# A change to a kernel

A Trainium2 kernel in Tile. Each change is traced through the code before it is run; then its result is given, and at the end why.

## The inputs

From the reference program:

~~~python
D_MODEL = 1024
BATCH = 1
SEQ = 256
DEPTH = 2
MEM_LEN = 256
EPS = 1e-6
D_FF = 2816
CONV_WIDTH = 3
CONV_CH = D_MODEL // 2
SWA_HEADS = 8
SWA_KV_HEADS = 2
SWA_HEAD_DIM = 64
WINDOW = 128
MOBA_HEADS = 8
MOBA_KV_HEADS = 4
MOBA_HEAD_DIM = D_MODEL // MOBA_HEADS
MOBA_BLOCK = 256
MOBA_TOPK = 3
MOBA_Q_CHUNK = 16
REL_BUCKETS = 32
REL_MAX_DIST = 128
REL_HEADS = SWA_HEADS
XA_HEADS = 4
XA_HEAD_DIM = 128
XA_W = XA_HEADS * XA_HEAD_DIM
N_EVEN = (DEPTH + 1) // 2
N_ODD = DEPTH // 2
SWA_Q_W = SWA_HEADS * SWA_HEAD_DIM
SWA_KV_W = SWA_KV_HEADS * SWA_HEAD_DIM
EVEN_IN = 3 * CONV_CH + SWA_Q_W + 2 * SWA_KV_W
EVEN_MIX = CONV_CH + SWA_Q_W
MOBA_Q_W = MOBA_HEADS * MOBA_HEAD_DIM
MOBA_KV_W = MOBA_KV_HEADS * MOBA_HEAD_DIM
ODD_IN = MOBA_Q_W + 2 * MOBA_KV_W
kernel_name = 'hybrid_shortconv_swa_moba_macaron'
_drawn_inputs = setup_inputs
def setup_inputs(seed: int = 0) -> dict:
    key = jax.random.key(seed)
    ks = jax.random.split(key, 32)
    f32 = jnp.float32
    def w(k, shape, fan_in):
        return jax.random.normal(k, shape, f32) * fan_in ** -0.5
    def gain(k, shape):
        return 1.0 + 0.02 * jax.random.normal(k, shape, f32)
    return {
        'x': jax.random.normal(ks[0], (BATCH, SEQ, D_MODEL), f32),
        'mem': jax.random.normal(ks[1], (BATCH, MEM_LEN, D_MODEL), f32),
        'ffn1_norm': gain(ks[2], (DEPTH, D_MODEL)),
        'ffn1_w_gate': w(ks[3], (DEPTH, D_MODEL, D_FF), D_MODEL),
        'ffn1_w_up': w(ks[4], (DEPTH, D_MODEL, D_FF), D_MODEL),
        'ffn1_w_down': w(ks[5], (DEPTH, D_FF, D_MODEL), D_FF),
        'mix_norm': gain(ks[6], (DEPTH, D_MODEL)),
        'ev_w_in': w(ks[7], (N_EVEN, D_MODEL, EVEN_IN), D_MODEL),
        'ev_conv_w': w(ks[8], (N_EVEN, CONV_WIDTH, CONV_CH), CONV_WIDTH),
        'ev_sinks': 0.5 * jax.random.normal(ks[9], (N_EVEN, SWA_HEADS), f32),
        'ev_w_out': w(ks[10], (N_EVEN, EVEN_MIX, D_MODEL), EVEN_MIX),
        'od_w_in': w(ks[11], (N_ODD, D_MODEL, ODD_IN), D_MODEL),
        'od_w_out': w(ks[12], (N_ODD, MOBA_Q_W, D_MODEL), MOBA_Q_W),
        'rel_bias': 0.2 * jax.random.normal(ks[13], (REL_BUCKETS, REL_HEADS), f32),
        'xa_norm': gain(ks[14], (DEPTH, D_MODEL)),
        'xa_w_q': w(ks[15], (DEPTH, D_MODEL, XA_W), D_MODEL),
        'xa_w_kv': w(ks[16], (DEPTH, D_MODEL, 2 * XA_W), D_MODEL),
        'xa_w_o': w(ks[17], (DEPTH, XA_W, D_MODEL), XA_W),
        'mem_norm': gain(ks[18], (D_MODEL,)),
        'ffn2_norm': gain(ks[19], (DEPTH, D_MODEL)),
        'ffn2_w_gate': w(ks[20], (DEPTH, D_MODEL, D_FF), D_MODEL),
        'ffn2_w_up': w(ks[21], (DEPTH, D_MODEL, D_FF), D_MODEL),
        'ffn2_w_down': w(ks[22], (DEPTH, D_FF, D_MODEL), D_FF),
        'final_norm': gain(ks[23], (D_MODEL,)),
    }
def setup_inputs(seed=0):
    import zlib
    import numpy as np
    out = dict(_drawn_inputs(seed))
    spreads = {}
    factors = {'ffn1_norm': 4.157,
     'ev_sinks': 5.402,
     'xa_norm': 8.0,
     'mem_norm': 8.0,
     'ffn2_norm': 6.158,
     'final_norm': 2.901}
    for name, (base, spread) in spreads.items():
        noise = np.random.default_rng([zlib.crc32(name.encode()), seed]).standard_normal(out[name].shape)
        drawn = base * np.exp(spread * noise) if base else spread * noise
        out[name] = __import__('jax').numpy.asarray(drawn.astype(out[name].dtype))
    for name, factor in factors.items():
        out[name] = (out[name] * factor).astype(out[name].dtype)
    return out
~~~

## The kernel

This version passes the check below. Parts that the changes do not touch are left out, as marked.

~~~python
import heapq
import math
from collections import deque
from contextlib import ExitStack
from itertools import chain
import numpy as np
import concourse.bacc as bacc
import concourse.bass as bass
import concourse.tile as tile
from concourse import mybir
from concourse.bass_utils import run_bass_kernel_spmd
from concourse.masks import make_identity
F32 = mybir.dt.float32
F32R = mybir.dt.float32r
AF = mybir.ActivationFunctionType
ALU = mybir.AluOpType
AX = mybir.AxisListType
PSUM = bass.MemoryType.PSUM
DRAM = bass.MemoryType.DRAM
P = 128
D = 1024
KT = D // P
S = 256
FF = 2816
FT = FF // P
DEPTH = 2
EPS = 1e-6
NEG = -1e30
BUCKETS = 32
MAX_DIST = 128
WINDOW = 128
WARM = 8
BLK = 8
CHUNK = 16
SIDE = 4
FIRST = KT * SIDE
STEP = S + SIDE * P
NTILES = 4 * (2 * KT * FT + FT * KT) + KT * 18 + KT * KT + KT * 16 + KT * KT + 2 * (KT * 12 + 4 * KT)
NORMS = ["ffn1_norm", "mix_norm", "xa_norm", "ffn2_norm"]
VCOL = {(n, l): (i * DEPTH + l) * KT for i, n in enumerate(NORMS) for l in range(DEPTH)}
VCOL["mem_norm"] = len(NORMS) * DEPTH * KT
VCOL["conv"] = VCOL["mem_norm"] + KT
VCOL["sinks"] = VCOL["conv"] + 3 * 4
NVEC = VCOL["sinks"] + 8
class Stream:
    AHEAD_BLOCKS = 4
    AHEAD_CHUNKS = 3
    BUFS = 5
    def __init__(self, nc, pool, first, src):
        self.nc, self.pool, self.first, self.src = nc, pool, first, src
        self.order = []
        self.raw, self.split = {}, {}
        self.n_loaded = FIRST // BLK
        self.n_split = 0
        self.due = deque()
        self.n_due = 0
        self.fine = False
        self.part = None
        self.ahead = 2
        self.pin = None
    def _raw(self):
        return self.pool.tile([P, CHUNK * P], F32, name="raw", bufs=4)
    def load_first(self, x, xT):
        rows = []
        for k in range(KT):
            if k % 2 == 0:
                t = self.raw[k // 2] = self._raw()
            o = k % 2 * STEP
            if k % 2 == 0 and k > 0:
                self.nc.sync.dma_start(x[:, k:k + 2], xT[:, k:k + 2])
            cuts = (0, S + P, STEP) if k == 0 else (0, STEP) if k == 1 else (S, STEP)
            for i, j in zip(cuts, cuts[1:]):
                (self.nc.scalar if k == 1 else self.nc.sync).dma_start(t[:, o + i:o + j], self.first[k][:, i:j])
            rows.append(t[:, o:o + S] if k < 2 else x[:, k])
        self.nc.sync.dma_start(x[:, :2], xT[:, :2])
        return rows
    def chunk_of(self, b):
        if b * BLK < FIRST:
            return b, (S, STEP + S)
        c, o = divmod(b * BLK - FIRST, CHUNK)
        return FIRST // BLK + c, (o * P, (o + BLK // 2) * P)
    def _load_to(self, n):
        while self.n_loaded < min(n, FIRST // BLK + (NTILES - FIRST) // CHUNK):
            c = self.n_loaded
            t = self.raw[c] = self._raw()
            self.nc.sync.dma_start(t, self.src[c - FIRST // BLK])
            self.n_loaded += 1
    def _due_to(self, n):
        while self.n_due < min(n, NTILES // BLK):
            self.due.append(self.n_due)
            self.n_due += 1
    def begin(self):
        b = self.due.popleft()
        c, (left, right) = self.chunk_of(b)
        self._load_to(c + 1)
        hi = self.pool.tile([P, BLK * P], F32R, name="whi", bufs=self.BUFS)
        lo = self.pool.tile([P, BLK * P], F32R, name="wlo", bufs=self.BUFS)
        self.split[b] = (hi, lo)
        self.split.pop(b - self.BUFS, None)
        self.n_split = b + 1
        return hi, lo, self.raw[c], left, right
    def piece(self, block, i, j):
        hi, lo, raw, left, right = block
        o = left + i * P if i < BLK // 2 else right + (i - BLK // 2) * P
        src, at = raw[:, o:o + (j - i) * P], slice(i * P, j * P)
        for ins in (self.nc.scalar.activation(hi[:, at], src, AF.Copy),
                    self.nc.vector.tensor_tensor(lo[:, at], src, hi[:, at].bitcast(F32), op=ALU.subtract)):
            if self.pin:
                self.pin(ins)
    def step(self):
        if self.part:
            self.piece(self.part, BLK // 2, BLK)
            self.part = None
        elif self.due:
            self.part = self.begin()
            self.piece(self.part, 0, BLK // 2)
    def fill(self):
        if self.part:
            self.step()
        if not self.due:
            return
        block = self.begin()
        cuts = (0, BLK // 2, BLK) if self.fine else (0, BLK)
        for i, j in zip(cuts, cuts[1:]):
            self.piece(block, i, j)
    def flush(self):
        while self.due or self.part:
            self.fill()
    def take(self, name, layer, row, col, n=1, rows=1):
        i = len(self.order)
        for k in range(n):
            at = k % 2 * P
            self.order.append((name, layer, row, col + k * P, 1) if n == 1 else
                              (name, layer, row, col + 2 * at + k // 2, 2) if rows == 1 else
                              (name, layer, row + at, col + k // 2, 2))
        b, o = divmod(i, BLK)
        assert o + n <= BLK and n in (1, 4)
        self._load_to(self.chunk_of(b)[0] + 1 + self.AHEAD_CHUNKS)
        self._due_to(b + 1 + self.ahead)
        while self.n_split <= b:
            self.fill()
        if self.part and self.n_split == b + 1 and o + n > BLK // 2:
            self.step()
        hi, lo = self.split[b]
        return hi[:, o * P:(o + n) * P], lo[:, o * P:(o + n) * P]
class Order:
    def __init__(self):
        self.t = 0.0
        self.tasks = []
        self.n = 0
        self.kept = False
    def after(self, delay, fn, cost):
        heapq.heappush(self.tasks, (self.t + delay, self.n, fn, cost))
        self.n += 1
    def run(self, fillers):
        fillers = deque(fillers)
        while self.tasks or fillers:
            if self.tasks and self.tasks[0][0] <= self.t:
                self._task()
                continue
            ready = fillers[0][0]() if fillers else math.inf
            if ready <= self.t or (fillers and not self.tasks):
                _, fn, cost = fillers.popleft()
                self.t = max(self.t, ready if ready < math.inf else self.t)
                self.t += cost
                fn()
            elif self.tasks and self.tasks[0][0] <= ready:
                self.t = self.tasks[0][0]
                self._task()
            else:
                self.t = ready
    def _task(self):
        _, _, fn, cost = heapq.heappop(self.tasks)
        self.t += cost
        fn()
def always():
    return 0.0
def paired(t):
    return t.rearrange("p (b a) -> p a b", b=2)
def halves(t):
    return t.rearrange("p (b a) -> p b a", b=2)
def unpaired(ps):
    return ps.rearrange("p (a b) -> p b a", b=2)
class Split:
    def __init__(self, t):
        v = t.rearrange("p (b m a) -> p b m a", b=2, m=2)
        self.v, self.hi, self.lo = v, v[:, :, 0], v[:, :, 1]
        self.both = paired(t)
        self.high, self.low = self.both[:, :P], self.both[:, P:]
def build(nc, tc, ctx, a):
    consts = ctx.enter_context(tc.tile_pool(name="consts", bufs=1))
    wpool = ctx.enter_context(tc.tile_pool(name="wpool", bufs=1))
    act = ctx.enter_context(tc.tile_pool(name="act", bufs=1))
    psum = ctx.enter_context(tc.tile_pool(name="psum", bufs=1, space=PSUM))
    dram = ctx.enter_context(tc.tile_pool(name="dram", bufs=1, space=DRAM))
    def acc_tile():
        return psum.tile([P, 512], F32, name="acc", bufs=4)
    def sc_tile():
        return psum.tile([P, 512], F32, name="sc", bufs=2)
    def tr_tile():
        return psum.tile([P, 512], F32, name="tr", bufs=2)
    def w1():
        return act.tile([P, S], F32, name="w1", bufs=8)
    def w2():
        return act.tile([P, 512], F32, name="w2", bufs=6)
    def p2():
        return act.tile([P, 512], F32R, name="p2", bufs=4)
    x = consts.tile([P, KT, S], F32, name="x")
    vecs = consts.tile([P, NVEC], F32, name="vecs")
    warm = consts.tile([P, P], F32, name="warm")
    nc.vector.memset(warm, 0.0)
    ws = Stream(nc, wpool, a["w0"], a["w"])
# ... lines 213 to 215 left out
    ident = consts.tile([P, P], F32, name="ident")
    make_identity(nc, ident)
    ones = consts.tile([P, 1], F32, name="ones")
    nc.gpsimd.memset(ones, 1.0)
    mhalf = consts.tile([P, 2], F32, name="mhalf")
    nc.gpsimd.memset(mhalf, -0.5)
    nc.scalar.activation(act.tile([P, 2], F32, name="ms", bufs=2), warm[:, :2], AF.Silu)
    pt = tr_tile()
    for _ in range(WARM):
        nc.tensor.matmul(pt[:, :P], warm, warm, start=True, stop=True)
    pe = Order()
    def col(key, k):
        c = VCOL[key] + k
        return vecs[:, c:c + 1]
    class Normed:
        pass
    def new_normed(key, name, n_bufs, keep=False):
        n = Normed()
        n.key = key
        n.x = [None] * KT
        n.name, n.n_bufs = name, n_bufs
        n.acc = None
        n.ready = False
        n.waiting = []
        n.keep = keep
        return n
    def normed_tile(n, k, src, stream=None):
        g = col(n.key, k)
        n.x[k] = x2 = Split(act.tile([P, 2 * S], F32R, name=n.name, bufs=n.n_bufs))
        nc.scalar.activation(x2.hi, halves(src), AF.Copy, scale=g)
        nc.vector.scalar_tensor_tensor(x2.lo, halves(src), g, x2.hi.bitcast(F32), op0=ALU.mult, op1=ALU.subtract)
        if stream is not None:
            squares(n, k, stream)
    def keep(ins):
        return tc.keep_in_program_order(ins) if pe.kept else ins
    def squares(n, k, stream, pairs=KT - 2):
        if k < pairs:
            if k % 2 == 0:
                return
            sq = w2()
            keep(nc.scalar.activation(sq, stream[:, k - 1:k + 1].rearrange("p k s -> p (k s)"), AF.Square))
            if k == 1:
                n.acc = sq
            else:
                keep(nc.vector.tensor_tensor(n.acc, n.acc, sq, op=ALU.add))
            if k == pairs - 1:
                two, n.acc = n.acc, act.tile([P, S], F32, name="sqacc", bufs=2)
                keep(nc.vector.tensor_tensor(n.acc, two[:, :S], two[:, S:], op=ALU.add))
        else:
            sq = act.tile([P, S], F32, name="sq", bufs=1)
            nc.scalar.activation(sq, stream[:, k], AF.Square)
            nc.vector.tensor_tensor(n.acc, n.acc, sq, op=ALU.add)
    def norm_scale(n, delay=2300, unpin=False, wide=True, turn=True):
        def sums():
            pt = tr_tile()
            ms = act.tile([P, 2], F32, name="ms", bufs=2)
            for t in range(2):
                part = n.acc[:, t * P:(t + 1) * P]
                if turn:
                    nc.tensor.transpose(pt[:, t * P:(t + 1) * P], part, ident)
                else:
                    keep(nc.tensor.matmul(pt[:, t:t + 1], part, ones, start=True, stop=True))
            if turn:
                nc.vector.tensor_reduce(ms, halves(pt[:, :S]), axis=AX.X, op=ALU.add)
            keep(nc.vector.tensor_scalar(ms, ms if turn else pt[:, :2], 1.0 / D, EPS, op0=ALU.mult, op1=ALU.add))
            n.rcol = act.tile([P, 2], F32, name="rcolm" if n.keep else "rcol", bufs=1 if n.keep else 2)
            nc.gpsimd.tensor_tensor(n.rcol, ms, mhalf, op=ALU.pow)
            pe.after(*((2900 if pe.kept else 2200, spread, 120) if wide else (1400, known, 0)))
        def spread():
            pt = tr_tile()
            for t in range(2):
                keep(nc.tensor.transpose(pt[:, t * P:(t + 1) * P], n.rcol[:, t:t + 1].to_broadcast([P, P]), ident))
            n.rbc = act.tile([P, S], F32, name="rbcm" if n.keep else "rbc", bufs=1 if n.keep else 2)
            keep(nc.scalar.activation(n.rbc, pt[:, :S], AF.Copy))
            known()
        def known():
            n.ready = True
            ws.fine = False
            if unpin:
                ws.pin = None
            if pe.kept:
                pe.kept, ws.ahead = False, ws.AHEAD_BLOCKS
            for fn in n.waiting:
                fn()
            n.waiting = []
        pe.after(delay, sums, 250)
    def when_scaled(n, fn):
        if n.ready:
            fn()
        else:
            n.waiting.append(fn)
    def mm(ps, w, x2, start, stop):
        keep(nc.tensor.matmul(ps, w[0], x2.both, start=start, stop=False))
        keep(nc.tensor.matmul(ps[:, :S], w[1], x2.high, start=False, stop=stop))
    def mm_narrow(ps, w, x2, start, stop):
        nc.tensor.matmul(ps[:, :S], w[0], x2.high, start=start, stop=False)
        nc.tensor.matmul(ps[:, :S], w[0], x2.low, start=False, stop=False)
        nc.tensor.matmul(ps[:, :S], w[1], x2.high, start=False, stop=stop)
    def join(out, ps):
        keep(nc.scalar.activation(halves(out), unpaired(ps[:, S:]), AF.Copy))
        keep(nc.vector.tensor_tensor(halves(out), unpaired(ps[:, :S]), halves(out), op=ALU.add))
        return out
    def group(name, layer, c, n, evac, scaled=True):
        cell = []
        def part(ks):
            def go():
                if ks[0] == 0:
                    cell.append(acc_tile())
                ps = cell[0]
                for k in ks:
                    mm_narrow(ps, ws.take(name, layer, k * P, c), n.x[k], k == 0, k == KT - 1)
                if ks[-1] == KT - 1:
                    src = unpaired(ps[:, :S])
                    if not scaled:
                        evac(src)
                        return
                    if not n.ready:
                        src = halves(w1())
                        nc.scalar.activation(src, unpaired(ps[:, :S]), AF.Copy)
                    when_scaled(n, lambda: evac(src))
            return always, go, len(ks) * 327
        return [part(range(4)), part(range(4, 8))]
    def group_tok(name, layer, c, n, evac):
        ps = []
        def part(ks):
            def go():
                if ks[0] == 0:
                    ps.extend(acc_tile() for _ in range(2))
                for k in ks:
                    wh, wl = (paired(w) for w in ws.take(name, layer, k * P, c, 4))
                    for t in range(2):
                        xh, xl = (n.x[k].v[:, t, h] for h in range(2))
                        nc.tensor.matmul(ps[t], xh, wh, start=k == 0, stop=False)
                        nc.tensor.matmul(ps[t], xh, wl, start=False, stop=False)
                        nc.tensor.matmul(ps[t], xl, wh, start=False, stop=k == KT - 1)
                if ks[-1] == KT - 1:
                    when_scaled(n, lambda: evac(ps))
            return always, go, len(ks) * 1300
        return [part(range(k, k + 2)) for k in range(0, KT, 2)]
    def add_to_x(j, part, nxt):
        nc.vector.tensor_tensor(halves(x[:, j]), part, halves(x[:, j]), op=ALU.add)
        normed_tile(nxt, j, x[:, j], x)
    def split_into(x2, src):
        nc.scalar.activation(x2.hi, src, AF.Copy)
        nc.vector.tensor_tensor(x2.lo, src, x2.hi.bitcast(F32), op=ALU.subtract)
        return x2
    def h_tile():
        return Split(act.tile([P, 2 * S], F32R, name="h", bufs=FT))
    def split_tile(src):
        return split_into(h_tile(), src)
    def split_all(parts):
        for hi, _, src in parts:
            nc.scalar.activation(hi, src, AF.Copy)
        for hi, lo, src in parts:
            nc.vector.tensor_tensor(lo, src, hi.bitcast(F32), op=ALU.subtract)
    def to_tokens(out):
        tok = dram.tile([S, D], F32, name="tok")
        to = tok.rearrange("(c i) (k p j) -> p k i c j", i=32, p=4, j=32)
        for k in range(0, KT, 2):
            t = act.tile([P, 2 * S], F32, name="q2", bufs=2)
            tc.keep_in_program_order(nc.vector.transpose(t, x[:, k:k + 2].rearrange("p k s -> p (k s)")))
            for p in range(4):
                for i in range(2):
                    tc.keep_in_program_order(nc.gpsimd.dma_start(
                        to[p, k + i], t[32 * p:32 * p + 32, i * S:(i + 1) * S].rearrange("i (c j) -> i c j", j=32)))
        nc.gpsimd.dma_start(out, tok.rearrange("(u q) f -> q u f", u=2))
    def ffn(which, layer, n, nxt, first=False, last=False):
        h = [None] * FT
        cur = {}
        def gates():
            for f in range(SIDE):
                cur[f, 0] = (acc_tile if f < SIDE // 2 else sc_tile)()
            for k in range(KT):
                for f in range(SIDE):
                    w = ws.take(f"{which}_w_gate", layer, k * P, f * P)
                    mm(cur[f, 0], w, n.x[k], k == 0, k == KT - 1)
            pe.kept, ws.pin = True, tc.keep_in_program_order
            ws.fill()
            for k in range(4):
                squares(n, k, x, KT)
            ws.fill()
            for f in range(SIDE):
                cur[f, 0] = join(w1(), cur[f, 0])
            ws.fill()
            for k in range(4, KT):
                squares(n, k, x, KT)
        def gate_up(f, part, ks):
            def go():
                if ks[0] == 0:
                    cur[f, part] = acc_tile()
                ps = cur[f, part]
                w = f"{which}_w_{'up' if part else 'gate'}"
                for k in ks:
                    mm(ps, ws.take(w, layer, k * P, f * P), n.x[k], k == 0, k == KT - 1)
                if ks[-1] == KT - 1:
                    if pe.kept:
                        ws.flush()
                    cur[f, part] = join(w1(), ps)
                    if part == 1:
                        when_scaled(n, lambda: evac(f, cur[f, 0], cur[f, 1]))
                    if not n.ready:
                        ws.flush()
            return always, go, len(ks) * 327
        def evac(f, g, u):
            nc.vector.tensor_tensor(g, g, n.rbc, op=ALU.mult)
            nc.scalar.activation(g, g, AF.Silu)
            ws.fill()
            nc.vector.tensor_tensor(u, g, u, op=ALU.mult)
            ws.fill()
            h[f] = split_tile(halves(u))
            ws.flush()
        def down(j):
            def go():
                ps = acc_tile()
                ws.fine = j == KT - 1
                for k in range(FT):
                    w = ws.take(f"{which}_w_down", layer, k * P, j * P)
                    (mm_narrow if ws.fine else mm)(ps, w, h[k], k == 0, k == FT - 1)
                t = w1()
                part = unpaired(ps[:, :S]) if ws.fine else halves(join(t, ps))
                nc.vector.scalar_tensor_tensor(halves(t), part, 0.5, halves(n.rbc), op0=ALU.mult, op1=ALU.mult)
                add_to_x(j, halves(t), nxt)
                ws.flush()
            return always, go, FT * 327
        def down_tok():
            late = 2 * (ws.BUFS - 1)
            half_r = act.tile([P, 2], F32, name="half_r", bufs=1)
            pe.after(30000, lambda: nc.vector.tensor_scalar(half_r, n.rcol, 0.5, None, op0=ALU.mult), 0)
            pss, got, mean = {}, {}, [EPS, EPS]
            def part(fs, *regions):
                c = regions[0][1] // 512
                def go():
                    for f in fs:
                        if (f, c) not in got:
                            got[f, c] = ws.take(f"{which}_w_down", layer, f * P, c * 512, 4)
                        for reg in regions:
                            u, c0, c1 = reg
                            if f == 0:
                                pss[reg] = (sc_tile if c == 1 and c1 - c0 == 512 else acc_tile)()[:, :c1 - c0]
                            ps = pss[reg]
                            wh, wl = (paired(w)[:, (c0 - c * 512) // 2:(c1 - c * 512) // 2] for w in got[f, c])
                            hh, hl = (h[f].v[:, u, m] for m in range(2))
                            nc.tensor.matmul(ps, hh, wh, start=f == 0, stop=False)
                            nc.tensor.matmul(ps, hh, wl, start=False, stop=False)
                            nc.tensor.matmul(ps, hl, wh, start=False, stop=f == FT - 1)
                    if fs[-1] == FT - 1:
                        for u, c0, c1 in regions:
                            evac_tok(u, slice(c0, c1), pss[u, c0, c1])
                return always, go, sum(len(fs) * (c1 - c0) * 654 // 512 for _, c0, c1 in regions)
            def evac_tok(u, at, ps):
                y = xtok[:, u, at]
                nc.vector.scalar_tensor_tensor(y, ps, half_r[:, u:u + 1], y, op0=ALU.mult, op1=ALU.add)
                ms = act.tile([P, 1], F32, name="mean", bufs=4)
                junk = w2()[:, :at.stop - at.start]
                nc.vector.tensor_tensor_reduce(junk, y, y, 1.0 / D, mean[u], ALU.mult, ALU.add, ms)
                mean[u] = ms
                if at.stop < D:
                    nc.gpsimd.tensor_tensor(y, y, gfin[:, at], op=ALU.mult)
                    return
                r = act.tile([P, 1], F32, name="rcol", bufs=2)
                nc.gpsimd.tensor_tensor(r, ms, mhalf[:, 0:1], op=ALU.pow)
                nc.vector.tensor_tensor(y, y, gfin[:, at], op=ALU.mult)
                out = a["out"][u * P:(u + 1) * P]
                cuts = (0, 384, 704, D)
                nc.scalar.activation(xtok[:, u, :cuts[1]], xtok[:, u, :cuts[1]], AF.Copy, scale=r)
                nc.scalar.dma_start(out[:, :cuts[1]], xtok[:, u, :cuts[1]])
                for i, j in zip(cuts[1:], cuts[2:]):
                    nc.vector.tensor_scalar(xtok[:, u, i:j], xtok[:, u, i:j], r, None, op0=ALU.mult)
                    nc.sync.dma_start(out[:, i:j], xtok[:, u, i:j])
            end = range(FT - late, FT)
            right = ((0, 512, D), (1, 512, 768), (1, 768, D))
            return [part(range(i, i + 2), (0, 0, 512), (1, 0, 512)) for i in range(0, FT, 2)] + [
                part(range(FT - late), *right)] + [part(end, reg) for reg in right]
        norm_scale(n, 17300 if first else 2300, unpin=True, turn=not first)
        parts = (range(4), range(4, KT))
        ups = [(always, gates, FIRST * 327)] if first else []
        ups += [gate_up(f, part, ks) for f in range(FT) for part in range(2) for ks in parts
                if not (first and part == 0 and f < SIDE)]
        if last:
            xtok = act.tile([P, 2, D], F32, name="bias", bufs=1)
            gfin = act.tile([P, D], F32, name="kT", bufs=1)
            src = a["final_norm"]
            nc.sync.dma_start(gfin, bass.AP(tensor=src.tensor, offset=src.offset, ap=[[0, P], [1, D]]))
            when_scaled(n, lambda: pe.after(6000, lambda: to_tokens(xtok), 0))
        pe.run(ups + (down_tok() if last else [down(j) for j in range(KT)]))
    def small(name):
        return act.tile([P, 2], F32, name=name, bufs=4)
    def normalize(pr, spans, den):
        inv = small("inv")
        nc.vector.reciprocal(inv, den)
        for t, (a0, a1) in enumerate(spans):
            nc.scalar.activation(pr[:, a0:a1], pr[:, a0:a1], AF.Copy, scale=inv[:, t:t + 1])
    CAUSAL = ((0, P), (P, 3 * P))
    FULL = ((0, S), (S, 2 * S))
    def softmax(pss, bias, sink):
        pr = w2()
        neg, den = small("neg"), small("den")
        for t, (a0, a1) in enumerate(CAUSAL):
            view = halves if len(pss[t].shape) == 3 else lambda v: v
            b = bias[:, :] if t else bias[:, P:]
            nc.vector.tensor_tensor_reduce(view(pr[:, a0:a1]), pss[t], view(b), -1.0,
                                           -NEG if sink is None else sink[1], ALU.add, ALU.min, neg[:, t:t + 1])
        for t, (a0, a1) in enumerate(CAUSAL):
            nc.scalar.activation(pr[:, a0:a1], pr[:, a0:a1], AF.Exp, bias=neg[:, t:t + 1], scale=-1.0,
                                 accum_out=den[:, t:t + 1])
        if sink is not None:
            es = small("es")
            nc.scalar.activation(es, neg, AF.Exp, bias=sink[0])
            ws.fill()
            nc.vector.tensor_tensor(den, den, es, op=ALU.add)
        else:
            ws.fill()
        normalize(pr, CAUSAL, den)
        return pr
    def q2_tile():
        return Split(act.tile([P, 2 * S], F32R, name="q2", bufs=2))
    def attend_all(n, q2, k2, v2, values, done):
        state = {}
        def go_scores():
            ps = state["ps"] = sc_tile()
            for t in range(2):
                out = ps[:, t * S:(t + 1) * S]
                qh, ql = (q2.v[:, t, m] for m in range(2))
                nc.tensor.matmul(out, qh, k2.high, start=True, stop=False)
                nc.tensor.matmul(out, qh, k2.low, start=False, stop=False)
                nc.tensor.matmul(out, ql, k2.high, start=False, stop=True)
            when_scaled(n, soft)
        def soft():
            ps, pr = state["ps"], w2()
            neg, den = small("neg"), small("den")
            nc.vector.tensor_reduce(neg, ps.rearrange("p (t k) -> p t k", t=2), axis=AX.X, op=ALU.max, negate=True)
            nc.vector.tensor_tensor(neg, neg, n.rs, op=ALU.mult)
            for t, (a0, a1) in enumerate(FULL):
                nc.scalar.activation(halves(pr[:, a0:a1]), unpaired(ps[:, a0:a1]), AF.Exp, bias=neg[:, t:t + 1],
                                     scale=n.rs[:, t:t + 1], accum_out=den[:, t:t + 1])
            ws.step()
            inv = small("inv")
            for t, (a0, a1) in enumerate(FULL):
                r = inv[:, t:t + 1]
                nc.vector.reciprocal(r, den[:, t:t + 1])
                if t == 0:
                    nc.vector.tensor_scalar(pr[:, a0:a1], pr[:, a0:a1], r, None, op0=ALU.mult)
                else:
                    nc.scalar.activation(pr[:, a0:a1], pr[:, a0:a1], AF.Copy, scale=r)
            ws.step()
            state["p"] = pr
            pe.after(4300, go_turn, 450)
        def go_turn():
            if len(turned) > 1:
                pe.after(500, go_turn, 0)
                return
            turned.append(True)
            pt, pr = tr_tile(), state["p"]
            for t in range(2):
                for u in range(2):
                    at = (2 * t + u) * P
                    nc.tensor.transpose(pt[:, at:at + P], pr[:, t * S + u * P:t * S + (u + 1) * P], ident)
            hi, lo = p2(), p2()
            nc.scalar.activation(hi, pt, AF.Copy)
            nc.vector.tensor_tensor(lo, pt, hi.bitcast(F32), op=ALU.subtract)
            ws.step()
            state["pT"] = [m.rearrange("p (b u a) -> p u a b", b=2, u=2) for m in (hi, lo)]
            pe.after(2200, go_weigh, 680)
        def go_weigh():
            if values() > pe.t:
                pe.after(min(values() - pe.t, 1300), go_weigh, 0)
                return
            turned.pop()
            out = tr_tile()[:, :S]
            hi, lo = state["pT"]
            for u in range(2):
                vh, vl = v2(u)
                ins = nc.tensor.matmul(out, vh, hi[:, u], start=u == 0, stop=False)
                if u == 0:
                    tc.keep_in_program_order(ins)
                nc.tensor.matmul(out, vh, lo[:, u], start=False, stop=False)
                nc.tensor.matmul(out, vl, hi[:, u], start=False, stop=u == 1)
            done(split_tile(unpaired(out)))
            ws.step()
        pe.after(1000, go_scores, 680)
    turned = []
    def weigh_two(prs, v2, store, delay):
        state = {}
        def go_turn():
            if turned:
                pe.after(400, go_turn, 0)
                return
            turned.append(True)
            first, last = tr_tile(), tr_tile()
            for s, pr in enumerate(prs):
                for to, at in ((0, 0), (1, 1)):
                    nc.tensor.transpose(first[:, s * S + to * P:s * S + (to + 1) * P], pr[:, at * P:(at + 1) * P], ident)
            for s, pr in enumerate(prs):
                nc.tensor.transpose(last[:, s * P:(s + 1) * P], pr[:, 2 * P:3 * P], ident)
            hi, lo, end = p2(), p2(), p2()
            nc.scalar.activation(hi, first, AF.Copy)
            nc.vector.tensor_tensor(lo, first, hi.bitcast(F32), op=ALU.subtract)
            end = Split(end)
            nc.scalar.activation(end.hi, halves(last[:, :S]), AF.Copy)
            nc.vector.tensor_tensor(end.lo, halves(last[:, :S]), end.hi.bitcast(F32), op=ALU.subtract)
            state["pT"] = (paired(hi), paired(lo)), (end.high, end.low)
            pe.after(1600, go_weigh, 1000)
        def go_weigh():
            turned.clear()
            out = tr_tile()
            for t, (ph, pl) in enumerate(state["pT"]):
                ps = out if t == 0 else out[:, S:]
                vh, vl = v2(t)
                nc.tensor.matmul(ps, vh, ph, start=t == 0, stop=False)
                nc.tensor.matmul(ps, vh, pl, start=False, stop=False)
                nc.tensor.matmul(ps, vl, ph, start=False, stop=t == 1)
            store(out.rearrange("p (q s) -> p s q", s=2))
            ws.flush()
        pe.after(delay, go_turn, 700)
    def attend_causal(q, k2, bias, prs):
        def go_scores():
            q2 = split_into(q2_tile(), halves(q))
            ps = sc_tile()
            for t, (out, kh, kl) in enumerate(((ps[:, :P], k2.hi[:, 0], k2.lo[:, 0]), (ps[:, P:3 * P], k2.high, k2.low))):
                qh, ql = (q2.v[:, t, m] for m in range(2))
                nc.tensor.matmul(out, qh, kh, start=True, stop=False)
                nc.tensor.matmul(out, qh, kl, start=False, stop=False)
                nc.tensor.matmul(out, ql, kh, start=False, stop=True)
            prs.append(softmax([ps[:, :P], unpaired(ps[:, P:3 * P])], bias, None))
        pe.after(1400, go_scores, 680)
    def attend_two(q, k2, v2, biases, sinks, done):
        state = {}
        def go_scores():
            q2 = split_into(q2_tile(), halves(q))
            both = [sc_tile(), sc_tile()]
            for t in range(2):
                ps = both[t][:, :(t + 1) * S]
                kh, kl = (paired(k)[:, :(t + 1) * P] for k in k2)
                qh, ql = (q2.v[:, t, m] for m in range(2))
                nc.tensor.matmul(ps, qh, kh, start=True, stop=False)
                nc.tensor.matmul(ps, qh, kl, start=False, stop=False)
                nc.tensor.matmul(ps, ql, kh, start=False, stop=True)
            state["p"] = [softmax([ps[:, :(t + 1) * S].rearrange("p (k s) -> p s k", s=2)[:, s] for t, ps in enumerate(both)],
                                  biases[s], sinks[s]) for s in range(2)]
            weigh_two(state["p"], v2, store, 5600)
        def store(out):
            x2 = h_tile()
            parts = [(slice(64 * s, 64 * s + 64), out[64 * s:64 * s + 64, s]) for s in range(2)]
            split_all([(x2.hi[r], x2.lo[r], halves(src)) for r, src in parts])
            done(x2)
        pe.after(1400, go_scores, 1000)
    def out_proj(name, layer, o, nxt, early):
        n_k = len(o)
        fillers = []
        for js, cuts in ((range(0, 4), (0, *early, n_k)), (range(4, 8), (0, n_k))):
            ps = {}
            for part, j in [(range(*cut), j) for cut in zip(cuts, cuts[1:]) for j in js]:
                def ready(part=part):
                    got = [o[k] for k in part]
                    return math.inf if any(g is None for g in got) else max(g[1] for g in got)
                def go(j=j, part=part, ps=ps):
                    if part[0] == 0:
                        ps[j] = acc_tile()
                    for k in part:
                        mm_narrow(ps[j], ws.take(name, layer, k * P, j * P), o[k][0], k == 0, k == n_k - 1)
                    if part[-1] == n_k - 1:
                        add_to_x(j, unpaired(ps[j][:, :S]), nxt)
                        ws.flush()
                fillers.append((ready, go, len(part) * 327))
        return fillers
    line = dram.tile([2, 8, 384], F32, name="line")
    dists = dram.tile([2, P, 8, 384], F32, name="dists")
    def make_bias(behind):
        t = act.tile([8, 768 + BUCKETS + 1], F32, name="kT", bufs=1)
        by, tab = t[:, :768], t[:, 768:]
# ... lines 686 to 699 left out
    def load_bias(which):
        t = act.tile([P, 8, 256], F32, name="bias", bufs=1)
        nc.gpsimd.dma_start(t, bass.AP(tensor=dists.tensor, offset=dists.offset + which * P * 8 * 384 + 127,
                                       ap=[[8 * 384 - 1, P], [384, 8], [1, 256]]))
        return t
    made = {}
    def k_groups(name, layer, c, n, k2):
        def evac(h):
            def fn(t):
                k = w1()
                nc.vector.tensor_tensor(halves(k), t, halves(n.rbc), op=ALU.mult)
                split_into(k2[h], halves(k))
            return fn
        return [f for h in range(4) for f in group(name, layer, c + h * P, n, evac(h))]
    def v_group(name, layer, c, n, vh, vl):
        def evac(pss):
            for t, ps in enumerate(pss):
                r = n.rcol[:, t:t + 1]
                nc.scalar.activation(vh[:, t], ps, AF.Copy, scale=r)
                nc.vector.scalar_tensor_tensor(vl[:, t], ps, r, vh[:, t].bitcast(F32), op0=ALU.mult, op1=ALU.subtract)
        return group_tok(name, layer, c, n, evac)
    def mem_v_group(layer, half, vh, vl):
        at = slice(half * S, (half + 1) * S)
        ps = []
        def evac(t):
            r = mn.rcol[:, t:t + 1]
            nc.scalar.activation(vh[:, t, at], ps[t], AF.Copy, scale=r)
            nc.vector.scalar_tensor_tensor(vl[:, t, at], ps[t], r, vh[:, t, at].bitcast(F32), op0=ALU.mult, op1=ALU.subtract)
        def part(k0):
            def go():
                if k0 == 0:
                    ps.extend(acc_tile()[:, :S] for _ in range(2))
                w = [[paired(w) for w in ws.take("xa_w_kv", layer, k * P, 512 + half * S, 4, 2)] for k in (k0, k0 + 2)]
                for t in range(2):
                    for k in range(k0, k0 + 4):
                        xh, xl = (mn.x[k].v[:, t, m] for m in range(2))
                        wh, wl = (w[:, k % 2 * P:(k % 2 + 1) * P] for w in w[(k - k0) // 2])
                        nc.tensor.matmul(ps[t], xh, wh, start=k == 0, stop=False)
                        nc.tensor.matmul(ps[t], xh, wl, start=False, stop=False)
                        nc.tensor.matmul(ps[t], xl, wh, start=False, stop=k == KT - 1)
                    if k0 + 4 == KT:
                        evac(t)
                if k0 + 4 == KT:
                    made[layer, half] = pe.t + 1300
            return always, go, 8 * 3 * 112
        return [part(0), part(4)]
    def collector(o, i):
        def done(t):
            o[i] = (t, pe.t + 900)
        return done
    def kv2_tiles():
        k = act.tile([P, 4 * S], F32R, name="kT", bufs=1)
        for s in range(4):
            r = slice(64 * (1 - s % 2), 64 * (1 - s % 2) + 64)
            nc.gpsimd.memset(k[r, s * S:(s + 1) * S].bitcast(F32), 0.0)
        v = act.tile([P, 2 * S], F32R, name="v", bufs=1)
        return (k[:, :2 * S], k[:, 2 * S:]), (v[:, :S], v[:, S:])
    def even_mixer(n, nxt, bias, sinks, kv2, extra):
        k2, v2 = kv2
        o = [None] * 8
        def evac_k(t):
            kT = w1()
            nc.vector.tensor_tensor(halves(kT), t, halves(n.rbc), op=ALU.mult)
            for s in range(2):
                r, at = slice(64 * s, 64 * s + 64), slice(s * S, (s + 1) * S)
                nc.scalar.activation(k2[0][r, at], kT[r], AF.Copy)
                nc.vector.tensor_tensor(k2[1][r, at], kT[r], k2[0][r, at].bitcast(F32), op=ALU.subtract)
        def evac_v(t):
            vT = w1()
            nc.vector.tensor_tensor(halves(vT), t, halves(n.rbc), op=ALU.mult)
            def go():
                pt = tr_tile()
                for i in range(2):
                    nc.tensor.transpose(pt[:, i * P:(i + 1) * P], vT[:, i * P:(i + 1) * P], ident)
                nc.scalar.activation(v2[0], pt[:, :S], AF.Copy)
                nc.vector.tensor_tensor(v2[1], pt[:, :S], v2[0].bitcast(F32), op=ALU.subtract)
            pe.after(800, go, 150)
        def evac_q(i):
            def fn(t):
                q = w1()
                nc.vector.scalar_tensor_tensor(halves(q), t, 64 ** -0.5, halves(n.rbc), op0=ALU.mult, op1=ALU.mult)
                attend_two(q, k2, lambda t: [v[:, t * P:(t + 1) * P] for v in v2], [bias[:, i], bias[:, i + 4]],
                           [[t[:, h:h + 1] for t in sinks] for h in (i, i + 4)], collector(o, 4 + i))
            return fn
        conv = {}
        def evac_c(c):
            def fn(t):
                conv[c] = act.tile([P, S], F32, name="cg", bufs=1)
                nc.scalar.activation(halves(conv[c]), t, AF.Copy)
            return fn
        def square_scale():
            n.rsq = act.tile([P, S], F32, name="sq", bufs=1)
            nc.scalar.activation(n.rsq, n.rbc, AF.Square)
        def evac_u(c):
            def fn(t):
                u = w1()
                nc.vector.tensor_tensor(halves(u), t, halves(n.rsq), op=ALU.mult)
                cv = act.tile([P, S + 2], F32, name="cv", bufs=2)
                nc.gpsimd.memset(cv[:, :2], 0.0)
                nc.gpsimd.tensor_tensor(cv[:, 2:], u, conv[c], op=ALU.mult)
                conv[c] = cv
            return fn
        def evac_b(c):
            def fn(t):
                cv = conv[c]
                taps = [col("conv", j * 4 + c) for j in range(3)]
                b = w1()
                nc.vector.tensor_tensor(halves(b), t, halves(n.rbc), op=ALU.mult)
                y = w1()
                nc.scalar.activation(y, cv[:, :S], AF.Copy, scale=taps[0])
                nc.vector.scalar_tensor_tensor(y, cv[:, 1:S + 1], taps[1], y, op0=ALU.mult, op1=ALU.add)
                nc.vector.scalar_tensor_tensor(y, cv[:, 2:S + 2], taps[2], y, op0=ALU.mult, op1=ALU.add)
                nc.vector.tensor_tensor(y, y, b, op=ALU.mult)
                collector(o, c)(split_tile(halves(y)))
                ws.flush()
            return fn
        W = "ev_w_in"
# ... lines 817 to 825 left out
    def odd_mixer(n, nxt, bias, extra):
        k2 = [h_tile() for _ in range(4)]
        vh, vl = (act.tile([P, 2, 512], F32R, name=name, bufs=1) for name in ("kT", "v"))
        o = [None] * 8
        prs = [[] for _ in range(4)]
        def evac_q(h):
            c, s = divmod(h, 2)
            def store(out):
                tiles = [h_tile() for _ in range(2)]
                split_all([(t.hi, t.lo, halves(out[:, i])) for i, t in enumerate(tiles)])
                for i, t in enumerate(tiles):
                    collector(o, 2 * c + i)(t)
            def fn(t):
                q = w1()
                nc.vector.scalar_tensor_tensor(halves(q), t, 128 ** -0.5, halves(n.rbc), op0=ALU.mult, op1=ALU.mult)
                attend_causal(q, k2[c], bias[:, h], prs[c])
                if s == 1:
                    weigh_two(prs[c], lambda t: [v[:, t, c * P:(c + 1) * P] for v in (vh, vl)], store, 6600)
            return fn
        W = "od_w_in"
# ... lines 846 to 850 left out
    def memory(layer, n, nxt, k2):
        o = [None] * 4
        v2 = act.tile([P, 2, 2, 512], F32R, name="bias", bufs=1)
        def scale():
            n.rs = small("rs")
            nc.vector.tensor_scalar(n.rs, n.rcol, 128 ** -0.5, None, op0=ALU.mult)
        def evac_q(h):
            def fn(t):
                at = slice(h * P, (h + 1) * P)
                attend_all(n, split_into(q2_tile(), t), k2[h], lambda u: (v2[:, 0, u, at], v2[:, 1, u, at]),
                           lambda: made.get((layer, h // 2), math.inf), collector(o, h))
                ws.step()
            return fn
        when_scaled(n, scale)
        norm_scale(n, wide=False)
        ws.pin = tc.keep_in_program_order
# ... lines 867 to 882 left out
    nsinks = consts.tile([P, 8], F32, name="nsinks")
    def biases():
        nc.vector.tensor_scalar(nsinks, vecs[:, VCOL["sinks"]:VCOL["sinks"] + 8], -1.0, None, op0=ALU.mult)
        make_bias(n.rbc)
        early["bias"] = load_bias(0)
    mn = new_normed("mem_norm", "h", FT, keep=True)
    def load_mem():
        mem = wpool.tile([P, KT, S], F32, name="raw", bufs=4)
        nc.sync.dma_start(mem, a["memT"])
        return mem
    def mem_scale():
        mem = load_mem()
        for k in range(KT):
            squares(mn, k, mem)
        norm_scale(mn, 30000)
# ... lines 898 to 901 left out
    def mem_keys(layer):
        k2 = act.tile([P, 4, 2 * S], F32R, name="k2", bufs=1)
        keys[layer] = [Split(k2[:, h]) for h in range(4)]
        pe.after(9000, lambda: [normed_tile(mn, k, m[:, k]) for m in [load_mem()] for k in range(KT)], 0)
        return k_groups("xa_w_kv", layer, 0, mn, keys[layer])
# ... lines 907 to 923 left out
def runs():
    n = 255 - np.arange(S)
    exact = BUCKETS // 2
    nf = np.maximum(n, 1).astype(np.float32)
    large = exact + (np.log(nf / np.float32(exact)) / np.float32(math.log(MAX_DIST / exact))
                     * np.float32(BUCKETS - exact)).astype(np.int32)
    bucket = np.where(n < exact, n, np.minimum(large, BUCKETS - 1))
    cuts = [0] + [i for i in range(1, S) if bucket[i] != bucket[i - 1]] + [S]
    return [(BUCKETS - 1 - int(bucket[i]), i, j) for i, j in zip(cuts, cuts[1:])]
def tokens_last(m):
    return np.ascontiguousarray(m.reshape(S, KT, P).transpose(2, 1, 0))
def kernel(**inputs):
# ... lines 936 to 939 left out
    a = {k: nc.dram_tensor(f"in_{k}", s, F32, kind="ExternalInput").ap() for k, s in shapes.items()}
    a["out"] = nc.dram_tensor("out", (S, D), F32, kind="ExternalOutput").ap()
# ... lines 942 to 950 left out
    first = np.empty((KT, P, STEP), inp["x"].dtype)
# ... lines 952 to 978 left out
~~~

## The check

Each version is built for the chip and then run in the instruction-level simulator with its race detector on. The run must end, and the outputs must be finite and agree with the reference within bounds. A version can fail by a data race, a semaphore race, a deadlock, NaN or inf, wrong values, a read of memory that it has not written, or a refusal by the build. The simulator fills memory that was never written with NaN and refuses most reads of bytes that still belong to an earlier tile. Tile gives a tile its slot at its first write; tiles of one tag take their slots in the order in which the code first writes them, while other ready work may be reordered; a deadlock over slots is found when the kernel is built. The race detector takes semaphore waits and drains, with what follows from them, as order. Queue order serves between TensorE's matmuls and transposes, except in the row-tile case below; on another engine it does not order a compute instruction's write after an earlier compute instruction's read, whatever the distance. It also counts as data races, when nothing orders them, two engines on one PSUM bank and 32-partition quadrant, reads included; two matmuls from different row tiles of one tiling mode into one bank and quadrant; and two Pool instructions in which different Q7 cores both read or both write the same 16 partitions, the cores being counted from each operand's start partition. A wait on an engine's compute instruction covers its earlier compute instructions. Most reads of SBUF or PSUM bytes last written under another tensor's name are refused, padding included.

## Change 1, to the kernel above

~~~diff
--- before.py
+++ after.py
@@ -291,12 +291,11 @@
         def known():
             n.ready = True
             ws.fine = False
-            if unpin:
+            if unpin and not pe.kept:
                 ws.pin = None
-            if pe.kept:
-                pe.kept, ws.ahead = False, ws.AHEAD_BLOCKS
-            for fn in n.waiting:
-                fn()
+            n.pending = len(n.waiting)
+            for i, fn in enumerate(n.waiting):
+                pe.after(i * 2620, fn, 0) if pe.kept else fn()
             n.waiting = []
         pe.after(delay, sums, 250)
     def when_scaled(n, fn):
@@ -396,6 +395,7 @@
             ws.fill()
             for f in range(SIDE):
                 cur[f, 0] = join(w1(), cur[f, 0])
+            ws._due_to(FIRST // BLK + 3)
             ws.fill()
             for k in range(4, KT):
                 squares(n, k, x, KT)
@@ -412,11 +412,16 @@
                         ws.flush()
                     cur[f, part] = join(w1(), ps)
                     if part == 1:
+                        if n.ready and pe.kept:
+                            n.pending += 1
                         when_scaled(n, lambda: evac(f, cur[f, 0], cur[f, 1]))
                     if not n.ready:
                         ws.flush()
             return always, go, len(ks) * 327
         def evac(f, g, u):
+            if pe.kept:
+                evac_steps(f, g, u)
+                return
             nc.vector.tensor_tensor(g, g, n.rbc, op=ALU.mult)
             nc.scalar.activation(g, g, AF.Silu)
             ws.fill()
@@ -424,6 +429,22 @@
             ws.fill()
             h[f] = split_tile(halves(u))
             ws.flush()
+        def evac_steps(f, g, u):
+            def gate():
+                keep(nc.vector.tensor_tensor(g, g, n.rbc, op=ALU.mult))
+                keep(nc.scalar.activation(g, g, AF.Silu))
+                pe.after(1300, high, 0)
+            def high():
+                keep(nc.vector.tensor_tensor(u, g, u, op=ALU.mult))
+                h[f] = Split(act.tile([P, 2 * S], F32R, name="h", bufs=FT))
+                keep(nc.scalar.activation(h[f].hi, halves(u), AF.Copy))
+                pe.after(1300, low, 0)
+            def low():
+                keep(nc.vector.tensor_tensor(h[f].lo, halves(u), h[f].hi.bitcast(F32), op=ALU.subtract))
+                n.pending -= 1
+                if not n.pending:
+                    pe.kept, ws.pin, ws.ahead = False, None, ws.AHEAD_BLOCKS
+            gate()
         def down(j):
             def go():
                 ps = acc_tile()
~~~

### Trace

1. The diff, hunk by hunk.
 - `known`: unpinning and clearing `pe.kept` no longer happen there when kept; `n.pending = len(n.waiting)`, and waiting functions go out as tasks 2620 apart.
 - `gates`: one `ws._due_to(FIRST // BLK + 3)`, so block 6 becomes due (tags `whi`, `wlo`, `raw`).
 - `gate_up`: `n.pending += 1` when ready and kept.
 - `evac`: when kept, hands over to `evac_steps`.
 - `evac_steps`: `gate`, `high`, `low`, 1300 apart, all kept; tags `w1` (g, u) and `h`; it ends kept mode at pending 0.

2. `ws._due_to(7)`. In `gates` the last takes are of block 3, so `_due_to(3 + 1 + 2)` has set `n_due` to 6, and blocks 0 to 3 are split. The first two `ws.fill()` calls split blocks 4 and 5. The third, formerly empty, now splits block 6. `chunk_of(6)` is 4 + (48 − 32)//16 = chunk 5; take on block 3 already called `_load_to(3 + 1 + 3)`, so chunk 5 is loaded. With `BUFS = 5`, block 6 needs the `whi`/`wlo` slots of block 1, whose matmuls were all issued in `gates` above. `split.pop(1)` removes a block not taken again. This closes at those matmuls.

3. New operands. `g * n.rbc` and `g * u` are SBUF F32 on VectorE; Silu and Copy run on ScalarE; `low` subtracts an SBUF F32R view seen as F32. These are the old operations with the same shapes, through `Split`. `n.rbc` is written in `spread` before `known()` is called; `h[f].hi` is written in `high` before `low` reads it. Legality and first writes close there.

4. The count of pending. `low` is its only decrement. The visible entries of `n.waiting` are the lambdas of `gate_up`; whether `biases` is also queued there stands in left-out lines. With four waiting evacuations the count starts at 4. Later f values add 1 before their evac, so no decrement precedes its increment. Nothing fails here from printed lines.

5. Slots of `w1`: `bufs=8`. In kept mode, who takes them and who frees them? `gates` joins four gate accumulators into four `w1` tiles, g0 to g3. Because `ups` skips part 0 for f < SIDE, the next four are the ups, u0 to u3. That is exactly 8. The ninth is the gate join of f = 4: `cur[f, part] = join(w1(), ps)`. The question is whether g0 or any other tile is already finished with in code order by then.

6. Times in `Order`, starting at 0 with printed tasks only. `norm_scale(n, 17300, ...)` queues `sums` at 17300.
 - `gates` costs 32 · 327 = 10464, so t = 10464 and kept is set.
 - Halves of 4 · 327 = 1308: u0 at 11772, 13080; u1 at 14388, 15696; u2 at 17004, 18312 (17004 is below 17300, so the second half runs first).
 - `sums`: t = 18562; `spread` is queued at 18562 + 2900 = 21462.
 - u3 at 19870, 21178. All eight `w1` tiles are now live, with four evacs waiting.
 - The first half of g4 at 22486; it takes only an `acc` bank.
 - `spread`: t = 22606, then `known`: evacs queued at 22606, 25226, 27846, 30466.

7. The next events. The task at 22606 runs evac 0: `gate()` issues `g*n.rbc` and Silu on g0, and queues `high` at 23906. At t = 22606 no task is due, and the filler is ready, so `run` takes the second half of g4: t = 23914, and its `fn()` issues its matmuls and `join(w1(), ps)`. Only after that does the loop see 23906 <= 23914 and issue `high`. So in code order the ninth `w1` tile's first write precedes `nc.vector.tensor_tensor(u, g, u, ...)`, the last reader of g0. u0 is finished later still, in `low`; g1 to u3 are untouched until 25226 and beyond. No slot is free at that point in code order.

8. Can the order be bent by the scheduler? Other ready work may be reordered, so an unpinned `high` could be hoisted. But `join` is wrapped in `keep`: the ScalarE Copy into the new tile and the VectorE add are both `tc.keep_in_program_order`, as `pe.kept` is still True. `high`'s VectorE multiply is also `keep(...)`. Following the chain:
 - the Copy of g4 into `w1` number nine waits for a slot, the earliest being g0's;
 - g0's release waits for `high`'s multiply;
 - that multiply is kept behind g4's VectorE add;
 - that add reads what the Copy of g4 writes.
 This is a closed cycle. It needs only order among kept instructions on the same engine.

9. Did the earlier version meet this? There, `known` cleared `pe.kept` and called all four evacs at 22606, before the second half of g4, so every reader of g0 to u3 preceded the ninth tile in code. The change removes precisely that. The slots agree with the passing code: eight live tiles at the time of `known`.

10. Does the result depend on the clock start? A common shift of t moves everything alike. Left-out tasks with a cost could move `spread` by one filler: if `known` came before the second half of u3, `high` 0 would be issued in time, and the ninth tile would find g0 done. No printed line adds such a task. If `biases` headed the waiting list, evac 0 would slip to 25226, worse for the ninth tile. `known` after the join of g4 would have hung the earlier version too.

11. Remaining places. Tag `h` has 22 slots; `high` takes them in f order during the first ffn, though later ones come in `split_tile` after kept ends. `mn` shares the tag, but its tiles' timing is partly in left-out lines. The `acc` tag keeps four banks and each join evacuates its bank, so it adds no separate fault. Data dependences between the delayed steps are tracked by Tile, so no race is seen.

12. Weighing. The slot cycle on `w1` is met at the first gate of f = 4, and under the printed clock holds on every schedule, since both ends are pinned. No value or race fault precedes it. The forecast is a deadlock over slots, found when the kernel is built; the doubt left is a cost in unseen tasks that shifts the clock by one half-group.

Verdict before the run: it deadlocks (chance of passing: 17 in 100).

### Result

The version deadlocked.

~~~text
DeadlockException: Deadlock detected!
Tile cv_2844 (needed by I-2845, InstMemset from kernel.py::819) is waiting for a slot of tag 'cv' (without tag= or offset=, a tile's tag is its name) of pool 'act' (bufs=2); all of that tag's slots are held by cv_2626, cv_2738.
Tile raw_541 (needed by I-542, InstDMACopy from kernel.py::86) is waiting for a slot of tag 'raw' (without tag= or offset=, a tile's tag is its name) of pool 'wpool' (bufs=4); all of that tag's slots are held by raw_276, raw_322, raw_379, raw_444.
Tile w1_408 (needed by I-409, InstActivation from kernel.py::314) is waiting for a slot of tag 'w1' (without tag= or offset=, a tile's tag is its name) of pool 'act' (bufs=8); all of that tag's slots are held by w1_251, w1_254, w1_257, w1_260, w1_294, w1_318, w1_344, w1_375.
If the tiles on a line above must be live at the same time, raise bufs= for their tag or give some of them another tag.
  line 963, in kernel: with tile.TileContext(nc, schedule_with_timeline_sim=True) as tc, ExitStack() as ctx:
~~~

## Trying a fix

Steps 7 and 8: `w1_408` is the gate join of f = 4; the eight holders, `w1_251` to `w1_375`, are g0 to u3. A repair must issue `high` before that kept join; gating the filler on `h[f - SIDE]` does so without more space.

~~~diff
--- before.py
+++ after.py
@@ -418,5 +418,7 @@
                     if not n.ready:
                         ws.flush()
-            return always, go, len(ks) * 327
+            def ready():
+                return math.inf if pe.kept and f >= SIDE and ks[-1] == KT - 1 and h[f - SIDE] is None else 0.0
+            return ready, go, len(ks) * 327
         def evac(f, g, u):
             if pe.kept:
~~~

The second half of g4 now waits for 23906, when `high` sets `h[0]`; its join comes at 25214, with g0 finished. `low` follows, so u4 at 27830 finds u0 finished, and g5 at 30446 finds five tiles finished against three taken. Pending reaches 0 near 35678. The wait cannot stall `run`, since tasks remain. The risk is unseen tasks that now run inside the longer kept span. Chance of passing: 80 in 100.

The patched version passed the check.

The run confirms that the cycle is gone and no other fault showed; it was not run on a chip. The cause's "A repair must issue `high`" is too strong: a ninth `w1` slot would also break this cycle, space permitting. The patch cures the fault by issuing the second half of g4 after `high`. The wait ignores `low`, so u4 still relies on the modelled clock for its slot; no run tests that alone.

## Why change 1 failed

The rule comes from the slot rule of the check and the code's `keep`: with all slots of a tag held, a kept first write needs the last reader of some held tile free to run before it.

On a chip. The build stops while the instructions are being ordered, so no program exists and nothing reaches a chip.

The trace in hindsight. The forecast was right; the clock of step 6 with steps 7 and 8 decided it. Three statements are false. Step 6 says that the first half of g4 "takes only an `acc` bank"; its first `take`, of block 8 in chunk 6, also calls `_load_to(10)` and so takes a new `raw` tile for chunk 9, which leaves the `w1` count as it was. Step 10 equates a shift "by one filler" with "`known` came before the second half of u3". That would be two fillers earlier: `known` stood between the halves of f = 4's gate, and one filler earlier is before its first half, which already suffices: `known` at 21298 would queue `high` at 22598, to be issued at 22606, ahead of the join at 23914. Step 11 says that `high` takes the `h` tiles "in f order". With `n.ready` set, the join of u4 starts f = 4's `gate` at once, so on the printed clock its `high` comes before that of f = 2, whose evacuation is queued for 27846; the `w1` cycle does not rest on this. The note on `biases` in steps 4 and 10 rested on left-out lines. The result settles that unseen tasks did not rescue the timing. The patched version ties the join to `h[f - SIDE]`, so g4's order no longer hangs on that clock.

To carry over. When an immediate evacuation becomes delayed tasks that stay in kept program order, replay the issue clock: count the live tiles of the tag at each new first write. Where all slots are held and that write is kept, check that the last reader of some held tile is issued before it or is free to run before it.
